# A change to a kernel

A Trainium2 kernel in Tile. Each change is traced through the code before it is run; then its result is given, and at the end why.

## The inputs

From the reference program:

~~~python
D_MODEL = 1024
BATCH = 1
SEQ = 1024
DEPTH = 1
MIX_WIDTH = D_MODEL
RWKV_WIDTH = MIX_WIDTH // 2
RWKV_HEAD = 64
RWKV_HEADS = RWKV_WIDTH // RWKV_HEAD
DECAY_LORA = 64
ICLR_LORA = 64
VMIX_LORA = 32
MLA_WIDTH = MIX_WIDTH - RWKV_WIDTH
MLA_V_HEAD = 64
MLA_HEADS = MLA_WIDTH // MLA_V_HEAD
MLA_NOPE = 64
MLA_ROPE = 32
Q_LORA = 384
KV_LORA = 256
ROPE_THETA = 10000.0
Q_BLOCK = 128
NORM_EPS = 1e-6
GN_EPS = 64e-5
SHIFT_WIDTH = 3 * RWKV_WIDTH + DECAY_LORA + ICLR_LORA
O_GR = SHIFT_WIDTH
O_CQ = O_GR + RWKV_WIDTH
O_CKV = O_CQ + Q_LORA
O_KR = O_CKV + KV_LORA
O_GM = O_KR + MLA_ROPE
IN_WIDTH = O_GM + MLA_WIDTH
kernel_name = 'hymba_rwkv7_mla_adaln_block'
_first_inputs = setup_inputs
~~~

The reference program's inputs, by name, type and shape:

~~~text
x: float32 [1, 1024, 1024]
c: float32 [1, 1024]
positions: int32 [1, 1024]
norm_g: float32 [1, 1024]
w_ada: float32 [1, 1024, 3072]
b_ada: float32 [1, 3072]
w_in: float32 [1, 1024, 3360]
w_vmix_down: float32 [0, 1024, 32]
mu_shift: float32 [1, 1664]
mu_vmix: float32 [0, 32]
w0: float32 [1, 512]
w_decay_up: float32 [1, 64, 512]
a0: float32 [1, 512]
w_iclr_up: float32 [1, 64, 512]
v0: float32 [0, 512]
w_vmix_up: float32 [0, 32, 512]
k_k: float32 [1, 512]
k_a: float32 [1, 512]
r_k: float32 [1, 8, 64]
lnx_w: float32 [1, 512]
lnx_b: float32 [1, 512]
q_norm_g: float32 [1, 384]
kv_norm_g: float32 [1, 256]
w_uq: float32 [1, 384, 768]
w_ukv: float32 [1, 256, 1024]
w_out: float32 [1, 1024, 1024]
final_g: float32 [1024]
~~~

## The kernel

This version passes the check below. Parts that the changes do not touch are left out, as marked.

~~~python
import math
from contextlib import ExitStack, contextmanager
import numpy as np
import concourse.bass as bass
import concourse.tile as tile
from concourse import mybir
from concourse._compat import with_exitstack
F32 = mybir.dt.float32
F32R = mybir.dt.float32r
BF16 = mybir.dt.bfloat16
I32 = mybir.dt.int32
AF = mybir.ActivationFunctionType
ALU = mybir.AluOpType
AX = mybir.AxisListType
PSUM = bass.MemoryType.PSUM
DRAM = bass.MemoryType.DRAM
P = 128
S = 1024
D = 1024
NK = D // P
HALF = 512
H = 8
NP = 4
RW = 512
C = 64
NC_ = S // C
O_LORA = 1536
O_GR = 1664
O_CQ = 2176
O_CKV = 2560
O_KR = 2816
O_GM = 2848
EPS = 1e-6
GN_EPS = 64e-5
KAPPA = math.exp(-0.5)
PRIO = 3000
QUICK = 30
BKR = 6
BV = 4
CB = {"GA": 10, "rq": 3, "KB": 2, "ST": 2, "N": 1}
AHEAD = 3
WRAW = 2
PREP = (0, 1, 2, 3, 4, 5, 7)
PROD = (8, 9, 13, 14)
TURN = (2, 3, 4, 5)
TMAT = (11, 13)
STEPS = (16, 16, 24, 24, 24, 24, 24, 24, 24, 24, 9)
RATE = (2.3, 2.3, 2, 2, 2, 2, 2, 2, 1.7, 0.7, 1)
SCALE = 96 ** -0.5
_COLS = [("c", 8), ("norm_g", 8), ("b_shift", 8), ("b_scale", 8), ("mu", 13), ("a0", 4), ("k_k", 4),
         ("k_a", 4), ("r_k", 4), ("lnx_w", 8), ("lnx_b", 8), ("q_g", 3), ("kv_g", 2),
         ("inv", 1), ("sgn", 1), ("hs_a", 1), ("hs_b", 1), ("ones", 1), ("pw", 1)]
_COL = {}
for _n, _k in _COLS:
    _COL[_n] = sum(k for _, k in _COLS[: len(_COL)])
NCOL = sum(k for _, k in _COLS)
_CST = [("ident", 128), ("blk", 128), ("cum", 128), ("m_a", 128), ("m_b", 128), ("caus", 128)]
_CS = {}
for _n, _k in _CST:
    _CS[_n] = (sum(k for _, k in _CST[: len(_CS)]), _k)
NCST = sum(k for _, k in _CST)
@with_exitstack
def hymba_kernel(ctx: ExitStack, tc: tile.TileContext, x, pos, cols, cst, winit, w_ada, b_gate, w_in, w_lora, w0,
                 w_uqn, w_uqr, w_k, w_v, w_out, final_g, out, dbg=None):
    nc = tc.nc
    V, A, G, T, SY = nc.vector, nc.scalar, nc.gpsimd, nc.tensor, nc.sync
    def tap(name, ap):
        if dbg is not None and name in dbg:
            SY.dma_start(dbg[name], ap)
    def pool(stack, name, bufs=1, **kw):
        if kw.get("space") is not DRAM:
            kw["reuse_waits"] = "tile"
        return stack.enter_context(tc.tile_pool(name=name, bufs=bufs, **kw))
    const = pool(ctx, "const")
    dram = pool(ctx, "dram", space=DRAM)
    colt = const.tile([P, NCOL], F32, name="colt")
    SY.dma_start(colt[:], cols)
    cstt = const.tile([P, NCST], F32, name="cstt")
    SY.dma_start(cstt[:], cst)
    def col(name, i=0):
        return colt[:, _COL[name] + i: _COL[name] + i + 1]
    def cs(name):
        a, n = _CS[name]
        return cstt[:, a: a + n]
    ident = cs("ident")
    identb = const.tile([P, P], BF16, name="identb")
    V.tensor_copy(identb[:], ident)
    causb = const.tile([P, P], BF16, name="causb")
    V.tensor_copy(causb[:], cs("caus"))
    rs = [const.tile([P, 8], F32, name=f"rs{i}") for i in range(2)]
    d_cos = dram.tile([P, S], F32, name="d_cos")
    d_sin = dram.tile([P, S], F32, name="d_sin")
    d_gate = dram.tile([1, D], F32, name="d_gate")
    d_bv = [dram.tile([P, S], F32, name=f"d_bv{p}") for p in range(NP)]
    d_y = [dram.tile([P, S], F32, name=f"d_y{p}") for p in range(NP)]
    d_gr = [dram.tile([P, S], F32, name=f"d_gr{p}") for p in range(NP)]
    d_gm = [dram.tile([P, S], F32, name=f"d_gm{p}") for p in range(NP)]
    d_c = [dram.tile([P, S], F32, name=f"d_c{p}") for p in range(5)]
    d_kr = dram.tile([2, 32, S], F32, name="d_kr")
    d_n = [dram.tile([32, 32, 32], F32, name=f"d_n{i}") for i in range(8)]
    d_w = [dram.tile([32, 32, 32], F32, name=f"d_w{i}") for i in range(8)]
    d_qr = dram.tile([2, H, 32, S], F32, name="d_qr")
    held = ExitStack()
# ... lines 104 to 107 left out
    hTh = [hpool.tile([P, S], F32R, name=f"hTh{k}") for k in range(NK)]
    hTl = [hpool.tile([P, S], F32R, name=f"hTl{k}") for k in range(NK)]
    w_in_r = w_in.rearrange("(k p) n -> p k n", p=P)
    def load_w(c0, m, dst=wpool, nb=4):
        parts = []
        for q in range(2):
            ks = slice(q * 4, q * 4 + 4)
            raw = wpool.tile([P, 4, P], F32, tag="wraw", name="wraw", bufs=WRAW)
            hi = dst.tile([P, 4, P], F32R, tag="whi", name="whi", bufs=nb - 1)
            lo = dst.tile([P, 4, P], F32R, tag="wlo", name="wlo", bufs=nb - 1)
            SY.dma_start(raw[:, :, :m], w_in_r[:, ks, c0:c0 + m])
            A.copy(hi[:, :, :m], raw[:, :, :m])
            G.tensor_tensor(lo[:, :, :m], raw[:, :, :m], hi[:, :, :m].bitcast(F32), ALU.subtract)
            parts.append((hi, lo))
        return parts
    def mm3(ps, m, w, hsl, k, first, last):
        hi, lo = w[k // 4]
        a, b = hTh[k][:, hsl], hTl[k][:, hsl]
        T.matmul(ps[:m], lhsT=hi[:, k % 4, :m], rhs=a, start=first, stop=False)
        T.matmul(ps[:m], lhsT=hi[:, k % 4, :m], rhs=b, start=False, stop=False)
        T.matmul(ps[:m], lhsT=lo[:, k % 4, :m], rhs=a, start=False, stop=last)
    evp = pool(ctx, "evp")
    banks = ExitStack()
    psM = pool(banks, "psM", 2, space=PSUM)
    banks_a = ExitStack()
    psA = pool(banks_a, "psA", 2, space=PSUM)
    left = ExitStack()
    lwp = pool(left, "lwp")
    LW = lwp.tile([P, S], F32, name="LW")
    hpi = lwp.tile([P, 1], F32, name="hpi")
    V.memset(hpi[:], math.pi / 2)
    a0h = lwp.tile([P, 4], F32, name="a0h")
    V.tensor_scalar(a0h[:], colt[:, _COL["a0"]:_COL["a0"] + 4], 0.5, None, ALU.mult)
    kah = lwp.tile([P, 4], F32, name="kah")
    V.tensor_scalar(kah[:], colt[:, _COL["k_a"]:_COL["k_a"] + 4], 0.5, None, ALU.mult)
    kam = lwp.tile([P, 4], F32, name="kam")
    V.tensor_scalar(kam[:], kah[:], -1.0, 1.0, ALU.mult, ALU.add)
    omu = lwp.tile([P, 13], F32, name="omu")
# ... lines 146 to 148 left out
    def etile(nm):
        return evp.tile([P, HALF], F32, tag="e2", name=nm, bufs=3)
    def evac_shift(ti, dest):
        carry = []
        def f(h, ps):
            if dest is None:
                o = etile("pst")
            else:
                o = rkvp.tile([P, HALF], F32, tag="v" if dest[1] == "v" else "kr", name=f"rkv_{dest}_{h}",
                              bufs=BV if dest[1] == "v" else BKR)
                rkv[dest + (h,)] = o
            A.activation(o[:], ps[:], AF.Copy, scale=omu[:, ti:ti + 1])
            V.scalar_tensor_tensor(o[:, 1:], ps[:, 0:HALF - 1], col("mu", ti), o[:, 1:], ALU.mult, ALU.add)
            if h == 0:
                cy = evp.tile([P, 1], F32, tag="cy", name="cy", bufs=4)
                V.tensor_scalar(cy[:], ps[:, HALF - 1:HALF], col("mu", ti), None, ALU.mult)
                carry.append(cy)
            else:
                V.tensor_tensor(o[:, 0:1], o[:, 0:1], carry[0][:], ALU.add)
            if dest is None:
                hs = slice(h * HALF, (h + 1) * HALF)
                A.activation(LW[0:64, hs], o[0:64], AF.Tanh)
                A.copy(LW[64:128, hs], o[64:128])
        return f
    def evac_gate(dst):
        def f(h, ps):
            tg = etile("tg")
            A.activation(tg[:], ps[:], AF.Tanh, scale=0.5)
            V.scalar_tensor_tensor(tg[:], tg[:], 1.0, ps[:], ALU.add, ALU.mult)
            SY.dma_start(dst[:, h * HALF:(h + 1) * HALF], tg[:])
        return f
    cc = colt[:, _COL["c"]:_COL["c"] + 8]
    csil = const.tile([P, 8], F32, name="csil")
    A.activation(csil[:], cc, AF.Tanh, scale=0.5)
    V.scalar_tensor_tensor(csil[:], csil[:], 1.0, cc, ALU.add, ALU.mult)
    V.tensor_scalar(csil[:], csil[:], 0.5, None, ALU.mult)
    w_ada_r = w_ada.rearrange("(e p) n -> p e n", p=P)
    GROUP = [(O_LORA, evac_shift(12, None)), (RW, evac_shift(4, (0, "k"))), (0, evac_shift(0, (0, "r")))]
    with ExitStack() as s0:
        st = pool(s0, "st0")
        xt = [ch.tile([P, D], F32, tag=t, name=f"xt{i}", bufs=CB[t])
              for i, t in enumerate(("rq", "rq", "rq", "KB", "KB", "ST", "ST", "N"))]
        bs1 = st.tile([P, 8], F32, name="bs1")
        V.tensor_scalar(bs1[:], colt[:, _COL["b_scale"]:_COL["b_scale"] + 8], 1.0, None, ALU.add)
        def load_ada(kt):
            parts = []
            for q in range(4):
                t = ch.tile([P, 2, 2, P], F32, tag="GA", name="wa", bufs=CB["GA"])
                for g in range(2):
                    SY.dma_start(t[:, :, g, :], w_ada_r[:, 2 * q:2 * q + 2, g * D + kt * P:g * D + (kt + 1) * P])
                parts += [t[:, 0], t[:, 1]]
            return parts
        for i in range(8):
            SY.dma_start(xt[i][:], x[i * P:(i + 1) * P, :])
        wa = [load_ada(0)]
        ws = [load_w(c0, P, *a) for (c0, _), a in zip(GROUP, ((), (), (st, 3)))]
        for i in range(8):
            junk = st.tile([P, D], F32, tag="junk", name="junk")
            ss = st.tile([P, 1], F32, tag="ss", name="ss", bufs=8)
            A.activation(junk[:], xt[i][:], AF.Square, accum_out=ss[:])
            V.tensor_scalar(ss[:], ss[:], 1.0 / D, EPS, ALU.mult, ALU.add)
            G.tensor_tensor(ss[:], ss[:], col("pw"), ALU.pow)
            V.tensor_scalar(xt[i][:], xt[i][:], ss[:], None, ALU.mult)
        acc = [[(psM if m == 0 else psA).tile([P, HALF], F32, tag=t, name=f"acc{m}{h}", bufs=1 if m == 1 else 2)
                for h, t in enumerate(tags)] for m, tags in enumerate((("mm", "mm"), ("rc", "ry"), ("rt", "rt")))]
        for kt in range(NK):
            w = wa[kt]
            if kt + 1 < NK:
                wa.append(load_ada(kt + 1))
            ma = st.tile([P, 2, P], F32, tag="ma", name="ma", bufs=2)
            V.tensor_scalar(ma[:], w[0], csil[:, 0:1], None, ALU.mult)
            for e in range(1, 8):
                V.scalar_tensor_tensor(ma[:], w[e], csil[:, e:e + 1], ma[:], ALU.mult, ALU.add)
            mp = psA.tile([P, 2], F32, tag="rp", name="mp")
            T.matmul(mp[:, 0:1], lhsT=ma[:, 0, :], rhs=col("ones"), start=True, stop=True)
            T.matmul(mp[:, 1:2], lhsT=ma[:, 1, :], rhs=col("ones"), start=True, stop=True)
            sc = st.tile([P, 2], F32, tag="sc", name="sc", bufs=2)
            V.tensor_scalar(sc[:, 0:1], mp[:, 0:1], col("b_shift", kt), None, ALU.add)
            V.tensor_scalar(sc[:, 1:2], mp[:, 1:2], bs1[:, kt:kt + 1], col("norm_g", kt), ALU.add, ALU.mult)
            for h in range(2):
                hs = slice(h * HALF, (h + 1) * HALF)
                tp = psA.tile([P, HALF], F32, tag="rp", name="tp")
                for j in range(4):
                    T.transpose(tp[:, j * P:(j + 1) * P], xt[h * 4 + j][:, kt * P:(kt + 1) * P], ident)
                hf = st.tile([P, HALF], F32, tag="hf", name="hf", bufs=2)
                A.activation(hf[:], tp[:], AF.Identity, scale=sc[:, 1:2], bias=sc[:, 0:1])
                A.copy(hTh[kt][:, hs], hf[:])
                V.tensor_tensor(hTl[kt][:, hs], hf[:], hTh[kt][:, hs].bitcast(F32), ALU.subtract)
                for m in range(3):
                    mm3(acc[m][h], P, ws[m], hs, kt, kt == 0, kt == NK - 1)
        for m in range(3):
            for h in range(2):
                GROUP[m][1](h, acc[m][h])
    for k in range(NK):
        tap(f"hT{k}", hTh[k][:].bitcast(F32))
    tap("LW", LW[:])
    def proj(c0, m, evac):
        def steps(w):
            for h in range(2):
                ps = psM.tile([P, HALF], F32, tag="mm", name="mm")
                for k in range(NK):
                    mm3(ps, m, w, slice(h * HALF, (h + 1) * HALF), k, k == 0, k == NK - 1)
                    if k == NK - 1:
                        evac(h, ps)
                    yield
        return lambda: load_w(c0, m), steps
    def shift_tile(p, nm):
        ti = {"r": 0, "k": 4, "v": 8}[nm] + p
        return proj(ti * P, P, evac_shift(ti, (p, nm)))
    def latent(which, c0, n, base):
        def ev(i):
            def f(h, ps):
                cr = etile("craw")
                A.copy(cr[:], ps[:])
                SY.dma_start(d_c[base + i][:, h * HALF:(h + 1) * HALF], cr[:])
                sq = etile("csq")
                A.activation(sq[:], ps[:], AF.Square)
                sp = psM.tile([P, 4], F32, tag="mm", name="lps")
                for j in range(4):
                    T.matmul(sp[:, j:j + 1], lhsT=sq[:, j * P:(j + 1) * P], rhs=col("ones"), start=True, stop=True)
                r = rs[which][:, h * 4:h * 4 + 4]
                if i == 0:
                    V.tensor_copy(r, sp[:])
                else:
                    V.tensor_tensor(r, r, sp[:], ALU.add)
                if i == n - 1:
                    V.tensor_scalar(r, r, 1.0 / (n * P), EPS, ALU.mult, ALU.add)
                    G.tensor_tensor(r, r, col("pw").to_broadcast([P, 4]), ALU.pow)
            return f
        return [proj(c0 + i * P, P, ev(i)) for i in range(n)]
    def tables():
        lim = 3.1415925
        for h in range(2):
            hs = slice(h * HALF, (h + 1) * HALF)
            pi_ = etile("pi_")
            SY.dma_start(pi_[:].bitcast(I32), pos[:, hs].to_broadcast([P, HALF]))
# ... lines 285 to 288 left out
            V.tensor_scalar(nn[:], ang[:], 1.0 / (2 * math.pi), 12582912.0, ALU.mult, ALU.add)
            V.tensor_scalar(nn[:], nn[:], 12582912.0, None, ALU.subtract)
            for part in (6.25, 0.033203125, 2 * math.pi - 6.25 - 0.033203125):
                V.scalar_tensor_tensor(ang[:], nn[:], -part, ang[:], ALU.mult, ALU.add)
            V.tensor_scalar(ang[:], ang[:], lim, -lim, ALU.min, ALU.max)
            V.scalar_tensor_tensor(nn[:], ang[:], -1.0, ang[:], ALU.mult, ALU.max)
            A.activation(nn[:], nn[:], AF.Sin, scale=-1.0, bias=hpi[:])
            A.activation(ang[:], ang[:], AF.Sin, scale=col("sgn"))
            SY.dma_start(d_cos[:, hs], nn[:])
            SY.dma_start(d_sin[:, hs], ang[:])
    def rotate(x, n, hs, dst, tile=None, tabs=None):
        swap = [(i + 16) % 32 for i in range(32)]
        tile = tile or (lambda nm, dt=F32: evp.tile([P, HALF], dt, tag="e2", name=nm, bufs=3))
        x = x[0:n]
        y = tile("rot")[0:n]
        V.stream_shuffle(y, x, swap)
        for i, (t, d) in enumerate(((x, d_cos), (y, d_sin))):
            if tabs is None:
                tab = tile("tab")[0:n]
                SY.dma_start(tab, d[0:n, hs])
            else:
                tab = tabs[i][:, hs]
            V.tensor_tensor(t, t, tab, ALU.mult)
        V.tensor_tensor(x, x, y, ALU.add)
        hi = tile("rh", F32R)[0:n]
        lo = tile("rl", F32R)[0:n]
        A.copy(hi, x)
        V.tensor_tensor(lo, x, hi.bitcast(F32), ALU.subtract)
        SY.dma_start(dst[0], hi.bitcast(F32))
        SY.dma_start(dst[1], lo.bitcast(F32))
    def krope():
        def ev(h, ps):
            hs = slice(h * HALF, (h + 1) * HALF)
            kr = etile("kraw")
            A.copy(kr[0:32], ps[0:32])
            rotate(kr, 32, hs, [d_kr[j, :, hs] for j in range(2)])
        return proj(O_KR, 32, ev)
    tm = pool(left, "tm")
    TTs = [ch.tile([P, 8, C], F32, name=f"TT{i}") for i in range(2)]
# ... lines 328 to 330 left out
    def t2(nm, shape=(P, 8, C)):
        return tm.tile(list(shape), F32, tag="t2", name=nm, bufs=5)
    def flat(t):
        return t[:].rearrange("p c t -> p (c t)")
    def prep(un):
        p, h = un["p"], un["h"]
        hs = slice(h * HALF, (h + 1) * HALF)
        cp = slice(p * P, (p + 1) * P)
        r, k = (rkv.pop((p, n, h)) for n in "rk")
        wl = tm.tile([P, P], F32, tag="wl", name="wl", bufs=2)
        SY.dma_start(wl[:], w_lora[:, cp])
        w0b = tm.tile([P, P], F32, tag="w0b", name="w0b", bufs=2)
        SY.dma_start(w0b[:], w0[:, cp].to_broadcast([P, P]))
        sq = t2("sq", (P, HALF))
        A.activation(sq[:], k[:], AF.Square, scale=col("k_k", p))
        yield
        ps = psA.tile([P, 4, P], F32, tag="rp", name="zps")
# ... lines 348 to 351 left out
        V.tensor_tensor(z[:], ps[:], w0b[:, None, :].to_broadcast([P, 4, P]), ALU.add)
        A.activation(z[:], z[:], AF.Tanh, scale=0.5)
        V.tensor_scalar(z[:], z[:], 0.5, 0.5, ALU.mult, ALU.add)
        ps = psA.tile([P, HALF], F32, tag="rp", name="nps")
        for i in range(4):
            T.matmul(ps[:, 2 * i:2 * i + 2], lhsT=sq[:, i * P:(i + 1) * P], rhs=cs("blk")[:, ::64],
                     start=True, stop=True)
        rn = tm.tile([P, 8], F32, tag="rn", name="rn", bufs=2)
# ... lines 360 to 362 left out
        ps = psA.tile([P, HALF], F32, tag="rp", name="aps")
        T.matmul(ps[:], lhsT=wl[64:128], rhs=LW[64:128, hs], start=True, stop=True)
        ta = t2("ta")
        A.activation(flat(ta), ps[:], AF.Tanh, scale=0.5, bias=a0h[:, p:p + 1])
        A.copy(sq[:].rearrange("p (a c) -> p a c", c=C), rn[:, :, None].to_broadcast([P, 8, C]))
        kw = t2("kw")
        V.tensor_scalar(kw[:], ta[:], kah[:, p:p + 1], kam[:, p:p + 1], ALU.mult, ALU.add)
        V.tensor_tensor(flat(kw), flat(kw), k[:], ALU.mult)
        yield
        ps = psA.tile([P, 8, C], F32, tag="rp", name="cps")
        for i in range(4):
            T.matmul(flat(ps)[:, i * P:(i + 1) * P], lhsT=z[:, i, :], rhs=cs("cum"), start=True, stop=True)
        E = tm.tile([P, 8, C + 1], F32, tag="E", name="E")
        G.memset(E[:, :, 0:1], 1.0)
        A.activation(E[:, :, 1:], ps[:], AF.Exp, scale=-KAPPA)
        Ei = t2("Ei")
        A.activation(Ei[:], ps[:], AF.Exp, scale=KAPPA)
        eL = ch.tile([P, 8], F32, tag="eL", name="eL", bufs=4)
        G.tensor_copy(eL[:], E[:, :, C])
        yield
        ps = psA.tile([P, HALF], F32, tag="rp", name="kps")
        for i in range(4):
            T.transpose(ps[:, i * P:(i + 1) * P], sq[:, i * P:(i + 1) * P], ident)
        kn = t2("kn")
        V.scalar_tensor_tensor(flat(kn), k[:], col("k_k", p), ps[:], ALU.mult, ALU.mult)
        kb = tm.tile([P, 8, 2, C], F32, tag="kb", name="kb", bufs=2)
        rq = ch.tile([P, 8, 2, C], F32, tag="rq", name="rq", bufs=CB["rq"])
        G.tensor_tensor(rq[:, :, 1, :], r[:].rearrange("p (c t) -> p c t", t=C), E[:, :, 1:], ALU.mult)
        for s in range(2):
            rows = slice(s * 64, s * 64 + 64)
            G.tensor_tensor(kb[rows, :, 1 - s, :], kw[rows], Ei[rows], ALU.mult)
        V.scalar_tensor_tensor(flat(kw), r[:], col("r_k", p), flat(kw), ALU.mult, ALU.mult)
# ... lines 395 to 400 left out
        ps = psA.tile([P, HALF], F32, tag="rp", name="bps")
        T.matmul(ps[:], lhsT=cs("blk"), rhs=flat(kw), start=True, stop=True)
        v = rkv.pop((p, "v", h))
        bv = t2("bv0", (P, HALF))
        V.tensor_tensor(bv[:], ps[:], v[:], ALU.mult)
# ... lines 406 to 408 left out
    def products(un, q, s):
        p, h, kb, rq = un["p"], un["h"], un["kb"], un["rq"]
        ps = psA.tile([P, 4, P], F32, tag="rp", name="gps")
# ... lines 412 to 417 left out
        ga = ch.tile([P, 4, P], F32, tag="GA", name="GA", bufs=CB["GA"])
# ... lines 419 to 424 left out
    def alloc_b(un):
        un["KB"] = ch.tile([P, 2, 8, C], F32, tag="KB", name="KB", bufs=CB["KB"])
        un["ST"] = ch.tile([P, 8, 2, C], F32, tag="ST", name="ST", bufs=CB["ST"])
    def turn_kb(un, s):
        ps = psA.tile([P, 8, C], F32, tag="rt", name="tps")
        rows = slice(s * 64, s * 64 + 64)
        for c in range(8):
            T.transpose(ps[:, c, :], un["kb"][rows, c, :, :].rearrange("p a t -> p (a t)"), ident[rows, rows])
        A.activation(un["KB"][:, s], ps[:], AF.Copy, scale=col("hs_b" if s else "hs_a"))
    def turn_v(un, q):
        qs = slice(q * 4, q * 4 + 4)
        ps = psA.tile([64, 4, P], F32, tag="rt", name="vps")
        for i in range(4):
            c = q * 4 + i
            T.transpose(ps[:, i, :], un["v"][:, c * C:(c + 1) * C], ident)
        A.copy(un["ST"][64:128, qs, 0, :], ps[:, :, 0:64])
        A.copy(un["ST"][0:64, qs, 1, :], ps[:, :, 64:128])
    def invert(un):
        i = 2 * un["p"] + un["h"]
        N = ch.tile([P, 32, 32], F32, tag="N", name="N", bufs=CB["N"])
        for q in range(4):
            SY.dma_start(N[q * 32:(q + 1) * 32], d_n[i][:])
        W = ch.tile([P, 8, 32], F32, tag="W", name="W")
        SY.dma_start(W[:].rearrange("p i t -> p (i t)"), winit)
        tp = ch.tile([P, 128], F32, tag="wtmp", name="wtmp")
# ... lines 450 to 458 left out
    def fetch(un):
        i = 2 * un["p"] + un["h"]
        TT = un["TT"] = TTs[un["h"]]
        dw = d_w[i][:].rearrange("(s c b) i j -> s b i c j", s=2, b=2)
        W1 = ch.tile([P, 8, 32], F32, tag="W1", name="W1")
        T1 = un["T1"] = ch.tile([P, 8, 32], F32, tag="T1", name="T1")
        for s in range(2):
            a = s * 64
            SY.dma_start(W1[a:a + 32], dw[s, 0])
            SY.dma_start(TT[a + 32:a + 64, :, 32:64], dw[s, 1])
            SY.dma_start(TT[a:a + 32, :, 0:32], dw[s, 0])
            V.transpose(flat(T1)[a:a + 32], flat(W1)[a:a + 32])
    def tmat(un):
        GA, TT, T1 = un["GA"], un["TT"], un["T1"]
        ps = psA.tile([P, 8, 32], F32, tag="rt", name="y1ps")
# ... lines 474 to 478 left out
        Y1 = ch.tile([P, 8, 32], F32, tag="Y1", name="Y1")
# ... lines 480 to 482 left out
        ps = psA.tile([P, 8, 32], F32, tag="rt", name="y2ps")
# ... lines 484 to 495 left out
    def quick():
        with tc.high_priority(offset=QUICK):
            yield
    def chain(un, nxt):
# ... lines 500 to 506 left out
        rcs = psA.tile([P, 2, 3, C], F32, tag="rc", name="rc", bufs=1)
        Y = un["Y"] = psA.tile([P, 8, C], F32, tag="ry", name="Y", bufs=1)
        for c in range(8):
# ... lines 510 to 513 left out
            UV = ch.tile([P, 2, C], F32, tag="UV", name="UV", bufs=3)
            X = ch.tile([P, C], F32, tag="X", name="X", bufs=2)
            last = c == 7 and nxt is None
            with quick():
# ... lines 518 to 520 left out
                if not last:
                    Sd = ch.tile([P, C], F32, tag="Sd", name="Sd", bufs=2)
# ... lines 523 to 545 left out
    def post(un):
        p, h, Y = un["p"], un["h"], un["Y"]
        hs = slice(h * HALF, (h + 1) * HALF)
        ys = evp.tile([P, 8, C], F32, tag="p2", name="ys", bufs=2)
        A.copy(ys[:], Y[:])
        s1 = evp.tile([P, 8], F32, tag="s1", name="s1")
# ... lines 552 to 555 left out
        y2 = evp.tile([P, 8, C], F32, tag="p2", name="y2", bufs=2)
        A.activation(y2[:], ys[:], AF.Square)
        s2 = evp.tile([P, 8], F32, tag="s2", name="s2")
# ... lines 559 to 562 left out
        for _ in range(3):
            yield
        for q in range(2):
            last = p == NP - 1 and h == 1
            ps = (psM if last else psA).tile([64, 4, P], F32, tag="mm" if last else "rt", name="ytps")
# ... lines 568 to 574 left out
        bv = evp.tile([P, HALF], F32, tag="p2", name="bv", bufs=2)
# ... lines 576 to 578 left out
        gr = evp.tile([P, HALF], F32, tag="p2", name="gr", bufs=2)
# ... lines 580 to 583 left out
    def gate_r(p):
        return proj(O_GR + p * P, P, evac_gate(d_gr[p]))
    def gate_m(p):
        return proj(O_GM + p * P, P, evac_gate(d_gm[p]))
    st2 = ExitStack()
    lat = {}
    def split_to(hi, lo, src, hi_eng="act", lo_eng="dve"):
        if hi_eng == "act":
            A.copy(hi, src)
        else:
            G.tensor_scalar(hi, src, 1.0, 1.0, ALU.mult, ALU.mult)
        (V if lo_eng == "dve" else G).tensor_tensor(lo, src, hi.bitcast(F32), ALU.subtract)
    def load_c(which, n, base, nm):
        chi = [cpool.tile([P, S], F32R, name=f"{nm}h{i}") for i in range(n)]
        clo = [cpool.tile([P, S], F32R, name=f"{nm}l{i}") for i in range(n)]
        for h in range(2):
            hs = slice(h * HALF, (h + 1) * HALF)
            if which:
                ps = psM.tile([P, HALF], F32, tag="mm", name="rps")
# ... lines 603 to 614 left out
    def load_up(w, g, n, c0, m, tag, raws, his, bufs=1):
        hi = his.tile([P, n, m], F32R, tag=tag + "h", name=tag + "h", bufs=bufs)
        lo = his.tile([P, n, m], F32R, tag=tag + "l", name=tag + "l", bufs=bufs)
        for k in range(n):
            raw = raws(tag + "r")[:, :m]
            SY.dma_start(raw, w[k * P:(k + 1) * P, c0:c0 + m])
            G.tensor_scalar(raw, raw, col(g, k), 1.0, ALU.mult, ALU.mult)
            split_to(hi[:, k], lo[:, k], raw)
        return hi, lo
    def up(ps, n, w, c0, m, ct, hs):
        hi, lo = w
        chi, clo = ct
        for k in range(n):
            T.matmul(ps, lhsT=hi[:, k, c0:c0 + m], rhs=chi[k][:, hs], start=k == 0, stop=False)
            T.matmul(ps, lhsT=hi[:, k, c0:c0 + m], rhs=clo[k][:, hs], start=False, stop=False)
            T.matmul(ps, lhsT=lo[:, k, c0:c0 + m], rhs=chi[k][:, hs], start=False, stop=k == n - 1)
            if k < n - 1:
                yield
    def load_qk(hp, raws=etile):
        return (load_up(w_k, "kv_g", 2, hp * P, P, "wk", raws, b1), load_up(w_uqn, "q_g", 3, hp * P, P, "wq", raws, b1))
    def heads_qk(hp, w):
        wk, wq = w
        for n, w, ct, dst in ((2, wk, lat["ckv"], KT), (3, wq, lat["cq"], QT)):
            for h in range(2):
                hs = slice(h * HALF, (h + 1) * HALF)
                ps = psM.tile([P, HALF], F32, tag="mm", name="qkps")
                yield from up(ps[:], n, w, 0, P, ct, hs)
                for s in range(2):
                    rows = slice(s * 64, s * 64 + 64)
                    t = dst[hp % 2]
                    A.copy(t[0:64, s, 0, hs], ps[rows])
                    V.tensor_tensor(t[0:64, s, 1, hs], ps[rows], t[0:64, s, 0, hs].bitcast(F32), ALU.subtract)
                yield
        for s in range(2):
            G.dma_start(QT[hp % 2][64:96, s], d_qr[:, 2 * hp + s].rearrange("j r t -> r j t"))
    KT, QT = [], []
    def qk_tiles(pool, b):
        KT.append(pool.tile([96, 2, 2, S], F32R, name=f"kt{b}"))
        QT.append(pool.tile([96, 2, 2, S], F32R, name=f"qt{b}"))
        for s in range(2):
            G.dma_start(KT[b][64:96, s], d_kr[:].rearrange("j r t -> r j t"))
    def latents():
        nonlocal cpool, b1
        left.close()
        cpool = pool(st2, "cT")
        b1 = pool(st2, "b1")
        lat["cq"] = load_c(0, 3, 0, "cq")
        yield
        lat["ckv"] = load_c(1, 2, 3, "ckv")
        yield
        lat["wr"] = [load_up(w_uqr, "q_g", 3, 0, P, "wq", etile, b1)]
        yield
    def values():
        nonlocal Vt
        right.close()
        Vt = pool(st2, "vt").tile([P, 8, NP, 2, 2, C], F32R, name="Vt")
        ckv = lat["ckv"]
        with ExitStack() as s2:
            b2 = pool(s2, "b2v")
            def raws(nm):
                return b2.tile([P, HALF], F32, tag="raw", name=nm, bufs=4)
            def qrope(i, h):
                hs = slice(h * HALF, (h + 1) * HALF)
                ps = psM.tile([P, HALF], F32, tag="mm", name="qrps")
                yield from up(ps[:], 3, lat["wr"][i], 0, P, lat["cq"], hs)
                q1 = b2.tile([P, HALF], F32, tag="q1", name="q1", bufs=2)
                A.copy(q1[:], ps[:])
                rotate(q1, P, hs, [d_qr[j, 4 * i:4 * i + 4, :, hs].rearrange("h r t -> (h r) t") for j in range(2)],
                       lambda nm, dt=F32: b2.tile([P, HALF], dt, tag=nm, name=nm, bufs=2), tabs)
                yield
            tabs = []
            lat["wr"].append(load_up(w_uqr, "q_g", 3, P, P, "wr", raws, b2))
            wv = load_up(w_v, "kv_g", 2, 0, 512, "wv", raws, b2)
            for d in (d_cos, d_sin):
                tabs.append(b2.tile([P, S], F32, name="tabs", tag="tabs", bufs=2))
                SY.dma_start(tabs[-1][:], d[:])
            yield from qrope(0, 0)
            for i in range(8):
                ps = psM.tile([P, HALF], F32, tag="mm", name="vps")
                ts_ = slice(i * P, (i + 1) * P)
                for k in range(2):
                    T.matmul(ps[:], lhsT=ckv[0][k][:, ts_], rhs=wv[0][:, k, :], start=k == 0, stop=False)
# ... lines 697 to 701 left out
                for s in range(2):
                    A.copy(Vt[:, i, :, s, s, :], pv[:, :, s, :])
                for s in range(2):
                    V.tensor_tensor(Vt[:, i, :, s, 1 - s, :], pv[:, :, s, :], Vt[:, i, :, s, s, :].bitcast(F32),
                                    ALU.subtract)
                yield
                if i in (0, 2, 4):
# ... lines 709 to 714 left out
    def gate_row():
        for q in range(4):
            qs = slice(q * 256, (q + 1) * 256)
            ag = wpool.tile([P, 256], F32, tag="ag", name="ag")
            for e in range(8):
                wg = wpool.tile([P, 256], F32, tag="wg", name="wg", bufs=2)
# ... lines 721 to 723 left out
                if e == 0:
                    V.tensor_scalar(ag[:], wg[:], csil[:, 0:1], None, ALU.mult)
                else:
                    V.scalar_tensor_tensor(ag[:], wg[:], csil[:, e:e + 1], ag[:], ALU.mult, ALU.add)
            gs = wpool.tile([1, 256], F32, tag="gs", name="gs")
            SY.dma_start(gs[:], b_gate[:, qs])
            gp = psM.tile([1, 256], F32, tag="mm", name="gp")
# ... lines 731 to 735 left out
    tiles = [shift_tile(0, "v"), shift_tile(1, "k"), shift_tile(1, "r"), shift_tile(1, "v")]
# ... lines 737 to 739 left out
    def filler():
        ws = [tiles[0][0]()]
        gr = gate_row()
        for i, (_, steps) in enumerate(tiles):
            if i + 1 < len(tiles):
                ws.append(tiles[i + 1][0]())
            if i == 9:
                tables()
            if i >= 4:
                next(gr, None)
            if i == len(tiles) - 1:
                while not turned:
                    yield
                la = latents()
                for j, _ in enumerate(steps(ws[i])):
                    if j % 3 == 0:
                        next(la, None)
                    yield
            else:
                yield from steps(ws[i])
        yield from values()
    def after(n):
        at_ = {}
        def put(j, f):
            at_.setdefault(j, []).append(f)
        if n < 8:
            g = prep(units[n])
            for j in PREP:
                put(j, lambda g=g: next(g, None))
            for j, (q, s) in zip(PROD, ((0, 0), (0, 1), (1, 0), (1, 1))):
                put(j, lambda q=q, s=s: products(units[n], q, s))
            put(PROD[3], lambda: invert(units[n]))
        if 1 <= n < 9:
            un = units[n - 1]
            put(0, lambda: alloc_b(un))
            put(1, lambda: fetch(un))
            for j, (f, a) in zip(TURN, ((turn_kb, 0), (turn_kb, 1), (turn_v, 0), (turn_v, 1))):
                put(j, lambda f=f, a=a: f(un, a))
            g2 = tmat(un)
# ... lines 779 to 788 left out
    for n in range(11):
        at_ = after(n)
        rec = chain(units[n - 2], units[n - 1] if n % 2 == 0 else None) if 2 <= n < 10 else None
        for j in range(STEPS[n]):
            if rec is not None:
                next(rec, None)
            for f in at_.pop(j, ()):
                f()
            if n == 8 and j == TURN[3]:
                turned.append(1)
            debt += RATE[n]
            while debt >= 1:
                next(fill, None)
                debt -= 1
        assert not at_, at_.keys()
    for _ in fill:
        pass
    held.close()
    banks_a.close()
    for p in range(NP):
        tap(f"y{p}", d_y[p][:])
        tap(f"gm{p}", d_gm[p][:])
    for p in range(5):
        tap(f"c{p}", d_c[p][:])
    tap("cos", d_cos[:])
    tap("sin", d_sin[:])
    yp_pool = pool(ctx, "yp", side="right")
    yg = [yp_pool.tile([P, S], F32, name=f"yg{p}") for p in range(NP)]
    st3 = ExitStack()
    qk_tiles(pool(st3, "qk1", side="right"), 1)
    at = pool(st3, "at", 2, side="right")
    psB = pool(banks, "psB", space=PSUM)
    rss = b1.tile([P, 8], F32, name="rss")
    V.tensor_scalar(rss[:], rs[0][:], SCALE, None, ALU.mult)
    rsn = b1.tile([P, 8], F32, name="rsn")
    V.tensor_scalar(rsn[:], rs[0][:], -SCALE, None, ALU.mult)
    PTs = {}
    def scores(hp, s, i):
        qh, ql = (QT[hp % 2][:, s, j] for j in range(2))
        kh, kl = (KT[hp % 2][:, s, j] for j in range(2))
        n = (i + 1) * P
        qs = slice(i * P, (i + 1) * P)
        sp = psB.tile([P, S], F32, tag="s", name="sp", bufs=2)
        for a in range(0, n, HALF):
# ... lines 833 to 835 left out
            T.matmul(sp[:, a:e], lhsT=qh[:, qs], rhs=kl[:, a:e], start=False, stop=False)
            T.matmul(sp[:, a:e], lhsT=ql[:, qs], rhs=kh[:, a:e], start=False, stop=not lastp)
            if lastp:
                T.matmul(sp[:, n - P:n], lhsT=identb[:], rhs=causb[:], start=False, stop=True)
        mx = at.tile([P, 1], F32, tag="mx", name="mx", bufs=4)
        V.reduce_max(mx[:], sp[:, 0:n], axis=AX.X)
        V.tensor_scalar(mx[:], mx[:], rsn[:, i:i + 1], None, ALU.mult)
        pr = at.tile([P, S], F32, tag="pr", name="pr", bufs=3)
        sm = at.tile([P, 1], F32, tag="sm", name="sm", bufs=4)
        A.activation(pr[:, 0:n], sp[:, 0:n], AF.Exp, scale=rss[:, i:i + 1], bias=mx[:], accum_out=sm[:])
        V.reciprocal(sm[:], sm[:])
        G.tensor_scalar(pr[:, 0:n], pr[:, 0:n], sm[:], 1.0, ALU.mult, ALU.mult)
        return pr
    def turn(hp, s, i, pr):
        g, b = i // 2, i % 2
        if b == 0:
            PTs[hp, s, g] = [[at.tile([P, 4, 256], F32R, tag=f"PT{w}", name=f"PT{w}", bufs=3) for w in "hl"]
                             for _ in range(0, i + 2, 4)]
        bs = slice(b * P, (b + 1) * P)
        for j0 in range(0, i + 1, 4):
            m = min(4, i + 1 - j0)
            th, tl = PTs[hp, s, g][j0 // 4]
            tp = psB.tile([P, 4, P], F32, tag="tp", name="tp", bufs=2)
            for j in range(m):
                T.transpose(tp[:, j, :], pr[:, (j0 + j) * P:(j0 + j + 1) * P], ident)
            A.copy(th[:, 0:m, bs], tp[:, 0:m])
            V.tensor_tensor(tl[:, 0:m, bs], tp[:, 0:m], th[:, 0:m, bs].bitcast(F32), ALU.subtract)
    def mix(hp, s, g):
        nj = 2 * g + 2
        yp = yg[hp]
        PT = PTs.pop((hp, s, g))
        op = psM.tile([P, 256], F32, tag="mm", name="op")
        for j in range(nj):
            a = P if j == nj - 1 else 0
            th, tl = PT[j // 4]
            lw = Vt[:, j, hp, s, :, :].rearrange("p a d -> p (a d)")
            T.matmul(op[:, a:256], lhsT=lw, rhs=th[:, j % 4, a:256], start=j == 0, stop=False)
            T.matmul(op[:, a:256], lhsT=lw, rhs=tl[:, j % 4, a:256], start=False, stop=j == nj - 1)
        gs = slice(g * 256, (g + 1) * 256)
        main = slice(s * 64, s * 64 + 64)
        rest = slice(64 - s * 64, 128 - s * 64)
        oc = evp.tile([P, 256], F32, tag="p2", name="oc", bufs=2)
        A.copy(oc[main], op[rest])
        V.tensor_tensor(oc[main], op[main], oc[main], ALU.add)
        G.tensor_tensor(yp[main, gs], oc[main], yp[main, gs], ALU.mult)
    def attend(hp):
        SY.dma_start(yg[hp][:], d_gm[hp][:])
        for s in range(2):
            for i in range(8):
                queue.append((hp, s, i, scores(hp, s, i)))
                if len(queue) > AHEAD:
                    drain()
    def drain():
        hp, s, i, pr = queue.pop(0)
        turn(hp, s, i, pr)
        if i % 2:
            mix(hp, s, i // 2)
    queue = []
    for hp in range(NP):
        if hp + 1 < NP:
            for _ in heads_qk(hp + 1, load_qk(hp + 1)):
                pass
        with tc.high_priority(offset=PRIO):
            attend(hp)
    with tc.high_priority(offset=PRIO):
        while queue:
            drain()
    st3.close()
    st2.close()
    banks.close()
    for p in range(NP):
        tap(f"yg{p}", yg[p][:])
    o1 = pool(ctx, "o1")
    psC = pool(ctx, "psC", 8, space=PSUM)
    gb = o1.tile([P, D], F32, name="gb")
    SY.dma_start(gb[:], d_gate[:].to_broadcast([P, D]))
    fg = o1.tile([P, D], F32, name="fg")
    SY.dma_start(fg[:], final_g.to_broadcast([P, D]))
    yh = [o1.tile([P, S], F32R, name=f"yh{k}") for k in range(8)]
    yl = [o1.tile([P, S], F32R, name=f"yl{k}") for k in range(8)]
    wo = {}
    for n in range(2):
        for k in range(8):
            if n == 0:
                if k < 4:
                    yr = o1.tile([P, S], F32, tag="yr", name="yr", bufs=2)
                    SY.dma_start(yr[:], d_y[k][:])
                else:
                    yr = yg[k - 4]
                for h in range(2):
                    hs = slice(h * HALF, (h + 1) * HALF)
                    split_to(yh[k][:, hs], yl[k][:, hs], yr[:, hs])
            raw = o1.tile([P, HALF], F32, tag="wor", name="wor", bufs=2)
            SY.dma_start(raw[:], w_out[k * P:(k + 1) * P, n * HALF:(n + 1) * HALF])
            G.tensor_tensor(raw[:], raw[:], gb[:, n * HALF:(n + 1) * HALF], ALU.mult)
            hi = o1.tile([P, HALF], F32R, tag="woh", name="woh", bufs=10)
            lo = o1.tile([P, HALF], F32R, tag="wol", name="wol", bufs=10)
            split_to(hi[:], lo[:], raw[:])
            wo[n, k] = (hi, lo)
    def omm(ps, n, k, i, first, last):
        ts_ = slice(i * P, (i + 1) * P)
        hi, lo = wo[n, k]
        T.matmul(ps, lhsT=yh[k][:, ts_], rhs=hi[:], start=first, stop=False)
        T.matmul(ps, lhsT=yh[k][:, ts_], rhs=lo[:], start=False, stop=False)
        T.matmul(ps, lhsT=yl[k][:, ts_], rhs=hi[:], start=False, stop=last)
    pso = [psC.tile([P, HALF], F32, tag="po", name="po") for _ in range(8)]
# ... lines 942 to 945 left out
    for i in range(8):
        xr = o1.tile([P, D], F32, tag="xr", name="xr", bufs=8)
        SY.dma_start(xr[:], x[i * P:(i + 1) * P, :])
        xo.append(xr)
        V.tensor_tensor(xr[:, 0:HALF], xr[:, 0:HALF], pso[i][:], ALU.add)
    for i in range(8):
        ps = psC.tile([P, HALF], F32, tag="po", name="po")
# ... lines 953 to 956 left out
        jk = o1.tile([P, D], F32, tag="jk", name="jk", bufs=1)
        ss = o1.tile([P, 1], F32, tag="oss", name="oss", bufs=2)
        A.activation(jk[:], xr[:], AF.Square, accum_out=ss[:])
        V.tensor_scalar(ss[:], ss[:], 1.0 / D, EPS, ALU.mult, ALU.add)
        G.tensor_tensor(ss[:], ss[:], col("pw"), ALU.pow)
        V.scalar_tensor_tensor(xr[:], xr[:], ss[:], fg[:], ALU.mult, ALU.mult)
        SY.dma_start(out[i * P:(i + 1) * P, :], xr[:])
def _layout(inputs):
    f = {k: np.asarray(v) for k, v in inputs.items()}
    def c(v):
        return np.ascontiguousarray(v)
    def colpack(v):
        return v.reshape(-1, P).T
    def two(v):
        return np.repeat(v.reshape(H, 1, 64), 2, axis=1).reshape(-1)
# ... lines 972 to 979 left out
    parts["inv"] = np.tile(inv.astype(np.float32), 8)
    parts["sgn"] = np.tile(np.repeat(np.array([-1.0, 1.0], np.float32), 16), 4)
# ... lines 982 to 984 left out
    parts["pw"] = np.full(P, -0.5, np.float32)
    cols = c(np.concatenate([colpack(parts[n]) for n, _ in _COLS], axis=1).astype(np.float32, copy=False))
    i = np.arange(P)
    same = (i[:, None] // 64) == (i[None, :] // 64)
    m, s, t = (i // 64)[:, None], (i % 64)[:, None], (i % 64)[None, :]
    tri = np.where((i // 64)[None, :] == 0, s < t, s <= t)
    one = np.float32(1)
    cst = {
        "ident": np.eye(P), "blk": same, "cum": same & (i[:, None] <= i[None, :]),
        "m_a": tri * np.where(m == 0, 0.5, 1.0), "m_b": tri * np.where(m == 0, 1.0, 0.5),
        "caus": np.where(i[None, :] > i[:, None], -1e30, 0.0),
    }
    w = np.zeros((4, 32, 8, 32), np.float32)
    for q in range(4):
        w[q, :, np.arange(8), 4 * np.arange(8) + q] = one
    cst = c(np.concatenate([cst[n].astype(np.float32) for n, _ in _CST], axis=1))
    uq = f["w_uq"][0].reshape(384, H, 96)
    ukv = f["w_ukv"][0].reshape(256, H, 128)
    return {
        "x": c(f["x"][0]), "pos": c(f["positions"].reshape(1, S)), "cols": cols, "cst": cst,
        "winit": w.reshape(P, 256),
        "w_ada": c(f["w_ada"][0]), "b_gate": c(ada[2 * D:].reshape(1, D)), "w_in": c(f["w_in"][0]),
# ... lines 1007 to 1011 left out
def kernel(**inputs):
    import concourse.bacc as _bacc
    from concourse.bass_utils import run_bass_kernel_spmd as _run
    arrays = _layout(inputs)
    nc = _bacc.Bacc("TRN2", target_bir_lowering=False, num_devices=1)
    args = [nc.dram_tensor(f"in_{n}", a.shape, mybir.dt.from_np(a.dtype), kind="ExternalInput").ap()
            for n, a in arrays.items()]
    out = nc.dram_tensor("out_0", (S, D), F32, kind="ExternalOutput").ap()
    with tile.TileContext(nc) as tc:
        hymba_kernel(tc, *args, out)
    r = _run(nc, [{f"in_{n}": a for n, a in arrays.items()}], core_ids=[0])
    return r.results[0]["out_0"].reshape(1, S, D)
~~~

## The check

Each version is built for the chip and then run in the instruction-level simulator with its race detector on. The run must end, and the outputs must be finite and agree with the reference within bounds. A version can fail by a data race, a semaphore race, a deadlock, NaN or inf, wrong values, a read of memory that it has not written, or a refusal by the build. The simulator fills memory that was never written with NaN and refuses most reads of bytes that still belong to an earlier tile. Tile gives a tile its slot at its first write; tiles of one tag take their slots in the order in which the code first writes them, while other ready work may be reordered; a deadlock over slots is found when the kernel is built. The race detector takes semaphore waits and drains, with what follows from them, as order. Queue order serves between TensorE's matmuls and transposes, except in the row-tile case below; on another engine it does not order a compute instruction's write after an earlier compute instruction's read, whatever the distance. It also counts as data races, when nothing orders them, two engines on one PSUM bank and 32-partition quadrant, reads included; two matmuls from different row tiles of one tiling mode into one bank and quadrant; and two Pool instructions in which different Q7 cores both read or both write the same 16 partitions, the cores being counted from each operand's start partition. A wait on an engine's compute instruction covers its earlier compute instructions. Most reads of SBUF or PSUM bytes last written under another tensor's name are refused, padding included.

## Change 1, to the kernel above

~~~diff
--- before.py
+++ after.py
@@ -38,7 +38,7 @@
 BKR = 6
 BV = 4
 CB = {"GA": 10, "rq": 3, "KB": 2, "ST": 2, "N": 1}
-AHEAD = 3
+AHEAD = 2
 WRAW = 2
 PREP = (0, 1, 2, 3, 4, 5, 7)
 PROD = (8, 9, 13, 14)
@@ -76,7 +76,6 @@
     colt = const.tile([P, NCOL], F32, name="colt")
     SY.dma_start(colt[:], cols)
     cstt = const.tile([P, NCST], F32, name="cstt")
-    SY.dma_start(cstt[:], cst)
     def col(name, i=0):
         return colt[:, _COL[name] + i: _COL[name] + i + 1]
     def cs(name):
@@ -84,9 +83,7 @@
         return cstt[:, a: a + n]
     ident = cs("ident")
     identb = const.tile([P, P], BF16, name="identb")
-    V.tensor_copy(identb[:], ident)
     causb = const.tile([P, P], BF16, name="causb")
-    V.tensor_copy(causb[:], cs("caus"))
     rs = [const.tile([P, 8], F32, name=f"rs{i}") for i in range(2)]
     d_cos = dram.tile([P, S], F32, name="d_cos")
     d_sin = dram.tile([P, S], F32, name="d_sin")
@@ -198,23 +195,15 @@
                     SY.dma_start(t[:, :, g, :], w_ada_r[:, 2 * q:2 * q + 2, g * D + kt * P:g * D + (kt + 1) * P])
                 parts += [t[:, 0], t[:, 1]]
             return parts
-        for i in range(8):
+        def load_x(i):
             SY.dma_start(xt[i][:], x[i * P:(i + 1) * P, :])
-        wa = [load_ada(0)]
-        ws = [load_w(c0, P, *a) for (c0, _), a in zip(GROUP, ((), (), (st, 3)))]
-        for i in range(8):
-            junk = st.tile([P, D], F32, tag="junk", name="junk")
             ss = st.tile([P, 1], F32, tag="ss", name="ss", bufs=8)
-            A.activation(junk[:], xt[i][:], AF.Square, accum_out=ss[:])
+            A.activation(hTl[i][:], xt[i][:], AF.Square, accum_out=ss[:])
             V.tensor_scalar(ss[:], ss[:], 1.0 / D, EPS, ALU.mult, ALU.add)
             G.tensor_tensor(ss[:], ss[:], col("pw"), ALU.pow)
             V.tensor_scalar(xt[i][:], xt[i][:], ss[:], None, ALU.mult)
-        acc = [[(psM if m == 0 else psA).tile([P, HALF], F32, tag=t, name=f"acc{m}{h}", bufs=1 if m == 1 else 2)
-                for h, t in enumerate(tags)] for m, tags in enumerate((("mm", "mm"), ("rc", "ry"), ("rt", "rt")))]
-        for kt in range(NK):
-            w = wa[kt]
-            if kt + 1 < NK:
-                wa.append(load_ada(kt + 1))
+        def modulation(kt):
+            w = wa.pop(kt)
             ma = st.tile([P, 2, P], F32, tag="ma", name="ma", bufs=2)
             V.tensor_scalar(ma[:], w[0], csil[:, 0:1], None, ALU.mult)
             for e in range(1, 8):
@@ -222,20 +211,47 @@
             mp = psA.tile([P, 2], F32, tag="rp", name="mp")
             T.matmul(mp[:, 0:1], lhsT=ma[:, 0, :], rhs=col("ones"), start=True, stop=True)
             T.matmul(mp[:, 1:2], lhsT=ma[:, 1, :], rhs=col("ones"), start=True, stop=True)
-            sc = st.tile([P, 2], F32, tag="sc", name="sc", bufs=2)
+            sc = st.tile([P, 2], F32, tag="sc", name="sc", bufs=3)
             V.tensor_scalar(sc[:, 0:1], mp[:, 0:1], col("b_shift", kt), None, ALU.add)
             V.tensor_scalar(sc[:, 1:2], mp[:, 1:2], bs1[:, kt:kt + 1], col("norm_g", kt), ALU.add, ALU.mult)
-            for h in range(2):
-                hs = slice(h * HALF, (h + 1) * HALF)
-                tp = psA.tile([P, HALF], F32, tag="rp", name="tp")
-                for j in range(4):
-                    T.transpose(tp[:, j * P:(j + 1) * P], xt[h * 4 + j][:, kt * P:(kt + 1) * P], ident)
-                hf = st.tile([P, HALF], F32, tag="hf", name="hf", bufs=2)
-                A.activation(hf[:], tp[:], AF.Identity, scale=sc[:, 1:2], bias=sc[:, 0:1])
-                A.copy(hTh[kt][:, hs], hf[:])
-                V.tensor_tensor(hTl[kt][:, hs], hf[:], hTh[kt][:, hs].bitcast(F32), ALU.subtract)
-                for m in range(3):
-                    mm3(acc[m][h], P, ws[m], hs, kt, kt == 0, kt == NK - 1)
+            scs[kt] = sc
+        def turn_x(kt, h):
+            hs = slice(h * HALF, (h + 1) * HALF)
+            sc = scs[kt]
+            tp = psA.tile([P, HALF], F32, tag="rp", name="tp")
+            for j in range(4):
+                T.transpose(tp[:, j * P:(j + 1) * P], xt[h * 4 + j][:, kt * P:(kt + 1) * P], ident)
+            hf = st.tile([P, HALF], F32, tag="hf", name="hf", bufs=2)
+            A.activation(hf[:], tp[:], AF.Identity, scale=sc[:, 1:2], bias=sc[:, 0:1])
+            A.copy(hTh[kt][:, hs], hf[:])
+            V.tensor_tensor(hTl[kt][:, hs], hf[:], hTh[kt][:, hs].bitcast(F32), ALU.subtract)
+        wa, scs = {}, {}
+        wa[0] = load_ada(0)
+        for i in range(4):
+            load_x(i)
+        SY.dma_start(cstt[:], cst)
+        V.tensor_copy(identb[:], ident)
+        V.tensor_copy(causb[:], cs("caus"))
+        ws = [load_w(c0, P, *a) for (c0, _), a in zip(GROUP[:2], ((), ()))]
+        wa[1] = load_ada(1)
+        for i in range(4, 8):
+            load_x(i)
+        ws.append(load_w(GROUP[2][0], P, st, 3))
+        acc = [[(psM if m == 0 else psA).tile([P, HALF], F32, tag=t, name=f"acc{m}{h}", bufs=1 if m == 1 else 2)
+                for h, t in enumerate(tags)] for m, tags in enumerate((("mm", "mm"), ("rc", "ry"), ("rt", "rt")))]
+        seq = [(0, 0), (1, 0), (0, 1), (1, 1)] + [(kt, h) for kt in range(2, NK) for h in range(2)]
+        modulation(0)
+        turn_x(*seq[0])
+        for i, (kt, h) in enumerate(seq):
+            if i + 1 < len(seq):
+                k2 = seq[i + 1][0]
+                if k2 not in scs:
+                    modulation(k2)
+                    if k2 + 1 < NK:
+                        wa[k2 + 1] = load_ada(k2 + 1)
+                turn_x(*seq[i + 1])
+            for m in range(3):
+                mm3(acc[m][h], P, ws[m], slice(h * HALF, (h + 1) * HALF), kt, kt == 0, kt == NK - 1)
         for m in range(3):
             for h in range(2):
                 GROUP[m][1](h, acc[m][h])
@@ -813,7 +829,7 @@
     tap("cos", d_cos[:])
     tap("sin", d_sin[:])
     yp_pool = pool(ctx, "yp", side="right")
-    yg = [yp_pool.tile([P, S], F32, name=f"yg{p}") for p in range(NP)]
+    yg = {}
     st3 = ExitStack()
     qk_tiles(pool(st3, "qk1", side="right"), 1)
     at = pool(st3, "at", 2, side="right")
@@ -878,7 +894,10 @@
         A.copy(oc[main], op[rest])
         V.tensor_tensor(oc[main], op[main], oc[main], ALU.add)
         G.tensor_tensor(yp[main, gs], oc[main], yp[main, gs], ALU.mult)
+        if g == 3 and s == 1 and hp < 2:
+            SY.dma_start(d_gm[hp][:], yp[:])
     def attend(hp):
+        yg[hp] = yp_pool.tile([P, S], F32, name=f"yg{hp}", tag="yg", bufs=2)
         SY.dma_start(yg[hp][:], d_gm[hp][:])
         for s in range(2):
             for i in range(8):
@@ -904,7 +923,7 @@
     st2.close()
     banks.close()
     for p in range(NP):
-        tap(f"yg{p}", yg[p][:])
+        tap(f"yg{p}", (yg[p] if p > 1 else d_gm[p])[:])
     o1 = pool(ctx, "o1")
     psC = pool(ctx, "psC", 8, space=PSUM)
     gb = o1.tile([P, D], F32, name="gb")
@@ -917,9 +936,9 @@
     for n in range(2):
         for k in range(8):
             if n == 0:
-                if k < 4:
+                if k < 6:
                     yr = o1.tile([P, S], F32, tag="yr", name="yr", bufs=2)
-                    SY.dma_start(yr[:], d_y[k][:])
+                    SY.dma_start(yr[:], (d_y[k] if k < 4 else d_gm[k - 4])[:])
                 else:
                     yr = yg[k - 4]
                 for h in range(2):
~~~

### Trace

1. Hunks in order.
 - `AHEAD` goes from 3 to 2: length of the attention `queue`; touches the lifetime of `pr` (3 slots).
 - The load of `cstt` and the copies into `identb` and `causb` leave the top and reappear inside the `s0` block.
 - `load_x(i)` joins load and norm of one x tile; the Square output moves from `junk` to `hTl[i]`; tag `junk` goes.
 - `modulation(kt)` takes from a dict `wa`, stores `scs[kt]`; tag `sc` gets 3 slots. `turn_x(kt, h)` holds the transpose part. A new `seq` runs them one step ahead of `mm3`.
 - `yg` becomes a dict; `yp_pool` holds 2 slots of tag `yg`; `mix` stores tiles 0 and 1 to `d_gm`; `attend` takes the tile.
 - The tap and the output loop read `d_gm[0]` and `d_gm[1]` for k = 4, 5 through `yr`.

2. Does anything read `cstt` before the moved DMA? `ident = cs("ident")` only makes a view. Between the old and new places the printed readers use `colt`: `a0h`, `kah`, `csil`, `bs1`. `load_x(0..3)` uses `col("pw")`, also `colt`. Lines 104 to 107 and 146 to 148 are left out; nothing is claimed about them beyond `omu` being created just before. The first printed readers are `V.tensor_copy(identb[:], ident)`, written after `SY.dma_start(cstt[:], cst)`, then `turn_x`. `identb` and `causb` are first read in `scores`. Program order gives Tile its dependencies, so this closes on the printed lines.

3. Is `hTl[i]` legal as a Square output? Its shape is [128, 1024], equal to `xt[i]` since S = D. The dtype is F32R, which `A.copy(hTh[kt][:, hs], hf[:])` also writes from ScalarE. The sum goes to `ss`, F32, through `accum_out`, so the accumulation itself is not narrowed. The Trainium skill's ScalarE table page says the accumulator adds the fp32 results, so the mean square does not pass through the rounded output.

4. Can the squares survive into a matmul? All eight `load_x` calls stand before `turn_x(0, 0)`. `turn_x(kt, h)` rewrites `hTl[kt][:, hs]` by VectorE, and `mm3` reads only that half `hsl`. For (0, 0): Square writes all of `hTl[0]`, VectorE overwrites columns 0 to 511, mm3 reads 0 to 511; columns 512 to 1023 are rewritten by `turn_x(0, 1)` at i = 1, before the matmuls of i = 2. Each half is overwritten for each kt by the end. The write after write between ScalarE and VectorE is on one tile, which the dependency tracking covers.

5. Run `seq` by hand: (0,0), (1,0), (0,1), (1,1), (2,0), (2,1), ... (7,1), 16 entries. Before the loop: `modulation(0)`, `turn_x(0,0)`.
 - i = 0: next is (1,0); 1 is not in `scs`, so `modulation(1)` pops `wa[1]`, loaded earlier; `wa[2]` is loaded; `turn_x(1,0)`; matmuls (0,0) with `kt == 0` starting.
 - i = 1: `turn_x(0,1)` with `scs[0]`; matmuls (1,0).
 - i = 2: `turn_x(1,1)`; matmuls (0,1) start the h = 1 banks.
 - i = 3: `modulation(2)`, `wa[3]` loaded, `turn_x(2,0)`; matmuls (1,1).
 - i = 13, next (7,0): `modulation(7)`; 8 < 8 fails, no load. i = 15: matmuls (7,1) with stop.
 Every `acc[m][h]` sees kt 0 to 7 in order, so start and stop bracket each sum.

6. Do interleaved h groups share a bank? Each acc is [128, 512] fp32, a whole 2 KiB bank. Tags mm 2, rc 1, ry 1, rt 2, rp 2 make 8 banks. The Trainium skill's PSUM page says a first matmul clears bits only in its own bank's quadrants, so no open sum is lost.

7. Slots. `sc`: `scs[3]` comes at i = 5, taking the slot of `scs[0]`, whose last reader `turn_x(0,1)` is at i = 1. `scs[2]` takes the third slot. `rp` order is mp0, tp00, mp1, tp10, tp01, tp11, mp2, tp20: each is evacuated by VectorE or ScalarE with no need of a later rp tile. `GA`: `wa[0]` and `wa[1]` take 8 of 10; `wa[2]` needs 4, two free and two from `wa[0]`, whose readers in `modulation(0)` come earlier.

8. Could the weight slots lock up? `whi` in `wpool` has `nb - 1` = 3 slots, but groups 0 and 1 write four tiles. The fourth, group 1 with k 4 to 7, waits for group 0's k 0 to 3, released after matmuls (3,1) at i = 7. It is first read at (4,0), i = 8. No matmul up to i = 7 needs it. `wraw` has 2 slots: the blocked fourth raw holds one; the fifth, group 2 k 0 to 3, uses the other and is needed at i = 0; the sixth, even if tied to the blocked slot, is needed only at i = 8. Group 2's `whi` sits in `st` with 2 slots. `turn_x(4,0)`, traced ahead, needs no weights. The order of raws is as before, and other ready work may pass the blocked copy. No cycle appears.

9. `AHEAD = 2`: after the third append, one drain. Three `pr` are live in code order against 3 slots, so the fourth Exp follows the turn of the first. The `PT` creation order lies in `turn` and `mix`, whose sequence is untouched.

10. `yg` rotation with 2 slots. At the start of `attend(2)` the queue still holds (1,1,6) and (1,1,7). Is `yg[0]` finished? Its last user, `mix(0,1,3)`, ran in the drains at the beginning of `attend(1)`, including the store. So `yg[2]` takes that slot with all accessors already traced. `attend(3)` takes the slot of `yg[1]`, whose `mix(1,1,3)` drained early in `attend(2)`. `yg[2]` finishes in `attend(3)`, `yg[3]` in the final drain. Every `yg[hp]` lookup in `mix` follows its `attend`.

11. Is the stored tile complete? `mix` runs s = 0 with g 0 to 3, then s = 1 with g 0 to 3; `main` covers rows 0 to 63, then 64 to 127. The condition `g == 3 and s == 1` is the eighth and last call, and the store follows that GpSimd multiply in program order. The DMA page of the Trainium skill warns that one queue does not order two DMAs; here `d_gm` is a Tile DRAM tile, so its load into `yg`, the store and the later load into `yr` are tracked with completion waits.

12. Output loop: k = 4, 5 read `d_gm[0]`, `d_gm[1]`, holding products rather than the old gates; k = 6, 7 read `yg[2]`, `yg[3]`, still live in `yp_pool` under `ctx`. `yr` fills six times through 2 slots, each consumed by `split_to` first. Space falls: two [128, 1024] tiles fewer in `yp`, `junk` gone, `sc` grows by a few bytes.

13. Weighing: no fault was found. The lines left out in `scores` and 104 to 107 do not bear on the changed accesses as far as printed. The riskiest new access is the reload of `d_gm[0]` and `d_gm[1]` after their store from a rotating slot; it is closed by `if g == 3 and s == 1 and hp < 2:` standing after the last multiply, with tracked DRAM tiles. The second is the Square into `hTl[i]`, closed by the rewrite in `turn_x`. The forecast is that the version passes.

Verdict before the run: it passes the check (chance of passing: 88 in 100).

### Result

The version passed the check.

## Why change 1 passed

A near version deadlocked:

~~~text
DeadlockException: Deadlock detected!
Tile yg2_6985 (needed by I-8208, InstDMACopy from kernel.py::882) is waiting for a slot of tag 'yg' of pool 'yp' (bufs=2); all of that tag's slots are held by yg0_6983, yg1_6984.
Tile oc_8507 (needed by I-8508, InstTensorCopy from kernel.py::878) is waiting for a slot of tag 'p2' of pool 'evp' (bufs=2); all of that tag's slots are held by oc_8374, oc_8434.
Tile op_8629 (needed by I-8630, InstMatmult from kernel.py::872) is waiting for a slot of tag 'mm' of pool 'psM' (bufs=2); all of that tag's slots are held by op_8494, op_8568.
[cut]
~~~

From that version to this one (the hunks that bear on the fault; 7 others are left out):

~~~diff
--- before.py
+++ after.py
@@ -814,5 +830,5 @@
     tap("sin", d_sin[:])
     yp_pool = pool(ctx, "yp", side="right")
-    yg = [yp_pool.tile([P, S], F32, name=f"yg{p}", tag="yg", bufs=2) for p in range(NP)]
+    yg = {}
     st3 = ExitStack()
     qk_tiles(pool(st3, "qk1", side="right"), 1)
@@ -879,5 +895,8 @@
         V.tensor_tensor(oc[main], op[main], oc[main], ALU.add)
         G.tensor_tensor(yp[main, gs], oc[main], yp[main, gs], ALU.mult)
+        if g == 3 and s == 1 and hp < 2:
+            SY.dma_start(d_gm[hp][:], yp[:])
     def attend(hp):
+        yg[hp] = yp_pool.tile([P, S], F32, name=f"yg{hp}", tag="yg", bufs=2)
         SY.dma_start(yg[hp][:], d_gm[hp][:])
         for s in range(2):
@@ -918,7 +937,7 @@
         for k in range(8):
             if n == 0:
-                if k < 4:
+                if k < 6:
                     yr = o1.tile([P, S], F32, tag="yr", name="yr", bufs=2)
-                    SY.dma_start(yr[:], d_y[k][:])
+                    SY.dma_start(yr[:], (d_y[k] if k < 4 else d_gm[k - 4])[:])
                 else:
                     yr = yg[k - 4]
~~~

The place most easily broken is the two-slot `yg` rotation: `yg[0]` and `yg[1]` must release their slots before `SY.dma_start(yg[hp][:], d_gm[hp][:])` fills `yg[2]` and `yg[3]`.

`mix` now ends a tile's life with `SY.dma_start(d_gm[hp][:], yp[:])` at `g == 3 and s == 1 and hp < 2`. The output loop takes k = 4 and 5 from `d_gm[k - 4]` through `yr`. The last use of `yg[0]` is thus `mix(0, 1, 3)`, drained at the second append of `attend(1)`; that of `yg[1]` comes at the same point of `attend(2)`.

The near version also gave tag `yg` two slots, but `yr = yg[k - 4]` served k = 4 to 7. Its `yg[0]` and `yg[1]` stayed live until the output projection.

The message names this: `yg2_6985`, wanted by `I-8208`, an `InstDMACopy`, waits while `yg0_6983` and `yg1_6984` hold all slots. The waits on `oc_8507` and `op_8629` are likely downstream: the multiply into `yp` needs the unloaded tile, so `oc` and then `op` are not freed.

The rule is in the message: a tile waits for a slot until a holder of its tag is released. The deadlock gave no program.

On a chip. No chip run of this version is shown, and a pass in the simulator leaves that open.

The trace in hindsight. Step 10 decided it: it finds the last user of `yg[0]` in the drains of `attend(1)` and that of `yg[1]` in those of `attend(2)`. Recounted with `AHEAD = 2`, two entries cross each boundary, so this holds. Step 12 supplies the other half, k = 4 and 5 reading `d_gm`. Step 13 dismisses the lines left out in `scores` and lines 104 to 107 without seeing them, which is a guess. The pass settles, for the check, the doubts over slots, the reload of `d_gm` and the squares in `hTl`.

To carry over. When a pool tag is cut below the number of tiles it serves, find each early tile's last use in the whole kernel and check that it does not depend on the write that needs the slot, or on work behind that write; a reader in a later phase keeps the slot held.
